# A change to a kernel

A Trainium2 kernel in Tile. Each change is traced through the code before it is run; then its result is given, and at the end why.

## The inputs

From the reference program:

~~~python
D_MODEL = 1024
BATCH = 1
SEQ = 256
DEPTH = 2
HEAD_DIM = 64
MLA_HEADS = 6
MLA_NOPE = 64
MLA_ROPE = 32
MLA_V = 64
MLA_Q_RANK = 256
MLA_KV_RANK = 128
ROPE_THETA = 10000.0
MLA_Q_BLOCK = 128
MOBA_HEADS = 6
MOBA_BLOCK = 256
MOBA_TOPK = 3
MOBA_Q_CHUNK = 32
DIL_PATTERNS = ((128, 1), (512, 4), (2048, 16))
DIL_GROUP_HEADS = 4
DIL_HEADS = DIL_GROUP_HEADS * len(DIL_PATTERNS)
N_ALIBI = DIL_HEADS + MOBA_HEADS
N_BRANCHES = 3
D_FF = 2816
NORM_EPS = 1e-6
NEG_INF = -1e30
MLA_IN = MLA_Q_RANK + MLA_KV_RANK + MLA_ROPE
MOBA_IN = 3 * MOBA_HEADS * HEAD_DIM
DIL_IN = 3 * DIL_HEADS * HEAD_DIM
GATE_IN = N_BRANCHES * D_MODEL
IN_COLS = MLA_IN + MOBA_IN + DIL_IN + GATE_IN
MLA_OUT = MLA_HEADS * MLA_V
MOBA_OUT = MOBA_HEADS * HEAD_DIM
DIL_OUT = DIL_GROUP_HEADS * HEAD_DIM
CHUNK = 64
Q_BLOCK = 128
LN_EPS = 1e-5
DEEPNORM_ALPHA = (2 * DEPTH) ** 0.25
DEEPNORM_BETA = (8 * DEPTH) ** -0.25
FFN_RES = 0.5
H_A = 8
HD_A = 64
ROT_A = HD_A // 4
ROPE_THETA_2 = 500000.0
H_B = 16
def setup_inputs(seed=0):
    out = dict(first_inputs(seed))
    for name, value in second_inputs(seed + 1).items():
        if name != "x":
            out[name + "_2"] = value
    return out
def setup_inputs(seed=0):
    import zlib
    import numpy as np
    out = dict(_drawn_inputs(seed))
    spreads = {}
    factors = {'ffn1_norm': 8.0,
     'mix_norm': 8.0,
     'q_norm': 8.0,
     'kv_norm': 8.0,
     'ffn2_norm': 8.0,
     'final_norm': 19.848,
     'gate_bias_2': 8.0,
     'diff_lambda_2': 6.29,
     'diff_subln_g_2': 33.563,
     'ssm_conv_b_2': 8.0,
     'ssm_A_log_2': 28.864,
     'ssm_D_2': 29.92,
     'ssm_norm_g_2': 26.24}
    for name, (base, spread) in spreads.items():
        noise = np.random.default_rng([zlib.crc32(name.encode()), seed]).standard_normal(out[name].shape)
        drawn = base * np.exp(spread * noise) if base else spread * noise
        out[name] = jnp.asarray(drawn.astype(out[name].dtype))
    for name, factor in factors.items():
        out[name] = (out[name] * factor).astype(out[name].dtype)
    return out
~~~

## The kernel

This version passes the check below. Parts that the changes do not touch are left out, as marked.

~~~python
import itertools
import math
from collections import deque
from contextlib import ExitStack
import numpy as np
import concourse.bass as bass
import concourse.tile as tile
from concourse import mybir
F32 = mybir.dt.float32
F32R = mybir.dt.float32r
I32 = mybir.dt.int32
AF = mybir.ActivationFunctionType
OP = mybir.AluOpType
AX = mybir.AxisListType
S, D, FF = 256, 1024, 2816
KD = D // 128
NCHK = FF // 256
BIG = 1e30
ROOT2 = (2 * 2) ** 0.25
SLOPES = [float(np.float32(2.0) ** np.float32(-8.0 * (i + 1) / 18)) for i in range(18)]
EXPLN = "natural_log_exp_and_others"
def constants():
    p = np.arange(128)
    q = np.arange(256)
    glob = {"ident": np.eye(128)}
    inv = np.float32(10000.0) ** (-np.arange(0, 32, 2, dtype=np.float32) / np.float32(32))
    ang = q.astype(np.float32)[:, None] * inv[None]
    inv2 = np.float32(500000.0) ** (-np.arange(8, dtype=np.float32) * np.float32(2.0) / np.float32(16))
    ang2 = q.astype(np.float32)[:, None] * inv2[None]
    for t in range(2):
        a, b = ang[128 * t:128 * t + 128], ang2[128 * t:128 * t + 128]
        glob[f"rope1_{t}"] = np.concatenate([np.cos(a), np.sin(a)], 1)
        glob[f"rope2_{t}"] = np.concatenate([np.cos(b), np.sin(b)], 1)
    qs = np.zeros((128, 9))
    for j in range(3):
        for o in range(2):
# ... lines 37 to 41 left out
    def table(f):
        d = np.concatenate([p[:, None] - p[None], p[:, None] + 128 - q[None]], 1)
        qq = np.concatenate([np.broadcast_to(p[:, None], (128, 128)),
                             np.broadcast_to(p[:, None] + 128, (128, 256))], 1)
        ok, val = f(d, qq - d, qq)
        return np.where(ok, val, -BIG)
    m1 = {
        "mla": table(lambda d, k, qq: (d >= 0, 0.0 * d)),
        "moba": table(lambda d, k, qq: (d >= 0, -1.0 * d)),
        "dil0": table(lambda d, k, qq: ((d >= 0) & (d <= 128), -1.0 * d)),
        "dil1": table(lambda d, k, qq: ((d >= 0) & (d % 4 == 0), -1.0 * d)),
        "dil2": table(lambda d, k, qq: ((d >= 0) & (d % 16 == 0), -1.0 * d)),
    }
    same = (p[:, None] // 64) == (p[None] // 64)
    zt = np.concatenate([np.where(p[:, None] < q[None], 0, -BIG),
                         np.where(p[:, None] < p[None], 0, -BIG)], 1)
    m2 = {
        "diff": table(lambda d, k, qq: (k // 64 <= qq // 64, 0.0 * d)),
        "upto": (p[:, None] <= p[None]) & same,
        "after": (p[:, None] > p[None]) & same,
        "chunk0": np.broadcast_to(p[:, None] < 64, (128, 128)),
        "chunk1": np.broadcast_to(p[:, None] >= 64, (128, 128)),
        "from": p[:, None] >= p[None],
        "ones": np.ones((128, 128)),
        "strict": zt,
    }
    res = {}
    for name, parts in (("glob", glob), ("m1", m1), ("m2", m2)):
        at, o = {}, 0
        for k, v in parts.items():
            at[k] = (o, v.shape[1])
            o += v.shape[1]
        res[name] = (np.ascontiguousarray(np.concatenate([np.asarray(v, np.float32) for v in parts.values()], 1)), at)
    return res
CONST = constants()
class Sub:
    def __init__(self, key, H, L):
        self.key, self.H, self.L = key, H, L
        self.nk, self.ncol = H.shape[1], H.shape[2]
class Weights:
    RAW, HL, JOB = 3, 6, 512
    def __init__(self, tc, ctx):
        self.nc, self.tc = tc.nc, tc
        self.raw = ctx.enter_context(tc.tile_pool(name="raw", bufs=self.RAW))
        self.hl = ctx.enter_context(tc.tile_pool(name="hl", bufs=self.HL))
        self.todo, self.ready = deque(), deque()
        self.fence, self.fenced = (), 0
        self.side, self.rate, self.owed = None, 0.0, 0.0
    def weave(self, side, rate):
        self.side, self.rate, self.owed = side, rate, 0.0
    def finish(self):
        if self.side is not None:
            for _ in self.side:
                pass
        self.side = None
    def step(self):
        self.owed += self.rate
        while self.side is not None and self.owed >= 1.0:
            self.owed -= 1.0
            try:
                next(self.side)
            except StopIteration:
                self.side = None
    def plan(self, key, ap, ks):
        self.todo += [(key, ap, ks, j) for j in range(ap.shape[1] // ks)]
    def make(self, pool):
        key, ap, ks, j = self.todo.popleft()
        _, nk, ncol = ap.shape
        if j == 0:
            self.cur = self.raw.tile([128, 2048], F32, name="raw")
            self.nc.sync.dma_start(self.cur[:, :nk * ncol].rearrange("p (k c) -> p k c", k=nk), ap)
        n = ks * ncol
        H = pool.tile([128, 1024], F32R, name="wH")
        L = pool.tile([128, 1024], F32R, name="wL")
        with ExitStack() as es:
            if self.fenced:
                self.fenced -= 1
                for ins in self.fence:
                    es.enter_context(self.tc.issue_after(ins.ins))
            for lo in range(0, n, self.JOB):
                hi = min(n, lo + self.JOB)
                raw = self.cur[:, j * n + lo:j * n + hi]
                self.nc.scalar.copy(H[:, lo:hi], raw)
                self.nc.vector.tensor_sub(L[:, lo:hi], raw, H[:, lo:hi].bitcast(F32))
        return Sub(key, *(x[:, :n].rearrange("p (k c) -> p k c", k=ks) for x in (H, L)))
    def prefetch(self, n):
        for _ in range(n):
            if self.todo:
                self.ready.append(self.make(self.hl))
    def next(self, key, pool=None):
        self.step()
        s = self.ready.popleft() if self.ready else self.make(pool or self.hl)
        assert s.key == key, (s.key, key)
        return s
class K:
    def __init__(self, ctx, tc, T, out, phases):
        nc = self.nc = tc.nc
        self.tc, self.T, self.out, self.phases = tc, T, out, phases
        self.V, self.A, self.P = nc.vector, nc.scalar, nc.tensor
        self.gp = ctx.enter_context(tc.tile_pool(name="glob", bufs=1))
        self.small = ctx.enter_context(tc.tile_pool(name="small", bufs=6))
        self.mp = ctx.enter_context(tc.tile_pool(name="mps", bufs=4, space=bass.MemoryType.PSUM))
        self.sp = ctx.enter_context(tc.tile_pool(name="sps", bufs=4, space=bass.MemoryType.PSUM))
        self.X = [self.gp.tile([128, D], F32, name=f"X{t}") for t in range(2)]
        self.XN = [self.gp.tile([128, D], F32, name=f"XN{t}") for t in range(2)]
        self.XH = self.gp.tile([128, KD, S], F32R, name="XH")
        self.XL = self.gp.tile([128, KD, S], F32R, name="XL")
        self.G = self.gp.tile([128, D], F32, name="gain")
        self.B = self.gp.tile([128, D], F32, name="shift")
        self.load_x(0)
        self.cg = self.load_const(self.gp, "glob")[0]
        self.ident = self.cg["ident"]
        self.W = Weights(tc, ctx)
        for ph, l in phases:
            for key, ap, ks in getattr(self, "plan_" + ph)(l):
                n = ap.shape[1]
                if not self.W.todo and ks < n:
                    self.W.plan(key, ap[:, :n // 2, :], ks)
                    ap = ap[:, n // 2:, :]
                self.W.plan(key, ap, ks)
    def load_x(self, t):
        self.nc.sync.dma_start(self.X[t], self.T["x"][0, 128 * t:128 * t + 128, :])
    def load_const(self, pool, name):
        arr, at = CONST[name]
        t = pool.tile([128, arr.shape[1]], F32, name="c_" + name)
        self.nc.sync.dma_start(t, self.T["c_" + name])
        return {k: t[:, o:o + n] for k, (o, n) in at.items()}, at
    def bcast(self, dst, src):
        n = dst.shape[1]
        self.nc.sync.dma_start(dst, bass.AP(tensor=src.tensor, offset=src.offset, ap=[[0, 128], [1, n]]))
    def m(self):
        return self.mp.tile([128, 512], F32, name="m")
    def s(self):
        return self.sp.tile([128, 512], F32, name="s")
    def mm3(self, out, aH, aL, bH, bL, first, last):
        self.P.matmul(out, aH, bH, start=first, stop=False)
        self.P.matmul(out, aH, bL, start=False, stop=False)
        self.P.matmul(out, aL, bH, start=False, stop=last)
    def split(self, H, L, src):
        a = self.A.copy(H, src)
        return a, self.V.tensor_sub(L, src, H.bitcast(F32))
    def rstd(self, vh, n=1):
        V = self.V
        y = self.small.tile([128, n], F32, name="nw_y")
        w = self.small.tile([128, n], F32, name="nw_w")
# ... lines 187 to 195 left out
    def norm_vec(self, t, acc, coef, kind):
        V, A = self.V, self.A
        X, XN = self.X[t], self.XN[t]
        if kind.startswith("rms"):
            ss = self.small.tile([128, 2], F32, name="ss")
# ... lines 201 to 205 left out
            vh = self.small.tile([128, 1], F32, name="vh")
# ... lines 207 to 213 left out
        else:
            st = self.small.tile([128, 2, 6], F32, name="bst")
            mv = self.small.tile([128, 2], F32, name="bmv")
# ... lines 217 to 221 left out
            vh = self.small.tile([128, 1], F32, name="vh")
# ... lines 223 to 232 left out
    def norm_pe(self, t):
        for n in range(2):
            ps = self.s()
            for j in range(4):
                k = 4 * n + j
                self.P.transpose(ps[:, 128 * j:128 * j + 128], self.XN[t][:, 128 * k:128 * k + 128], self.ident)
            ts = slice(128 * t, 128 * t + 128)
            last = self.split(self.XH[:, 4 * n:4 * n + 4, ts], self.XL[:, 4 * n:4 * n + 4, ts],
                              ps.rearrange("p (k c) -> p k c", k=4))
        return last
    def x(self, k, t):
        ts = slice(128 * t, 128 * t + 128)
        return self.XH[:, k, ts], self.XL[:, k, ts]
    def load_norm(self, i):
        g, b = self.norms[i][1:]
        self.bcast(self.G, g)
        if b is not None:
            self.bcast(self.B, b)
    def tail(self, units, i, coef):
        kind = self.norms[i][0]
        self.W.prefetch(4)
        for t in range(2):
            for f in units(t):
                f()
            self.norm_vec(t, self.acc[t], coef, kind)
            if t == 0 and kind != "ln_out":
                self.norm_pe(t)
    def carry(self):
        self.W.fence = self.norm_pe(1)
        self.W.fenced = 4
    def ffn_aps(self, ph, l):
        T = self.T
        if ph in ("f1", "f2"):
            n = "ffn1" if ph == "f1" else "ffn2"
            return T[n + "_w_gate"][l], T[n + "_w_up"][l], T[n + "_w_down"][l]
        n = "ffn1" if ph == "g1" else "ffn2"
        w = T[n + "_w_in_2"][l]
        return w[:, :FF], w[:, FF:], T[n + "_w_out_2"][l]
    def plan_ffn(self, ph, l):
        g, u, d = self.ffn_aps(ph, l)
        g, u, d = (w.rearrange("(k p) c -> p k c", p=128) for w in (g, u, d))
        p = []
        for c in range(NCHK):
            p.append(("G", g[:, :, 256 * c:256 * c + 256], 4))
            p.append(("U", u[:, :, 256 * c:256 * c + 256], 4))
            if c:
                p.append(("D", d[:, 2 * c - 2:2 * c, :], 1))
        p.append(("D", d[:, 2 * NCHK - 2:, :], 1))
        return p
    def plan_f1(self, l): return self.plan_ffn("f1", l)
    def plan_f2(self, l): return self.plan_ffn("f2", l)
    def plan_g1(self, l): return self.plan_ffn("g1", l)
    def plan_g2(self, l): return self.plan_ffn("g2", l)
    def ffn(self, i, l):
        W, A, V = self.W, self.A, self.V
        es = ExitStack()
        hp = es.enter_context(self.tc.tile_pool(name="ffn", bufs=3))
        tp = es.enter_context(self.tc.tile_pool(name="tail", bufs=4))
        HT = {}
        def hidden(ps):
            sl = hp.tile([128, 256], F32, name="sl")
            A.activation(sl, ps[:, :256], AF.Silu)
            V.tensor_mul(sl, sl, ps[:, 256:])
            return sl
        def hbuf(c):
            HT[c] = (hp.tile([128, 2, S], F32R, name="hH"), hp.tile([128, 2, S], F32R, name="hL"))
# ... lines 299 to 313 left out
        for t in range(2):
# ... lines 315 to 317 left out
            ts = slice(128 * t, 128 * t + 128)
            self.split(HT[0][0][:, :, ts], HT[0][1][:, :, ts], ps[:, :256].rearrange("p (f c) -> p f c", f=2))
        self.acc = [[self.m() for _ in range(2)] for _ in range(2)]
        def down(c, w, f, t, n):
            ts = slice(128 * t, 128 * t + 128)
            ns = slice(512 * n, 512 * n + 512)
            self.mm3(self.acc[t][n], HT[c][0][:, f, ts], HT[c][1][:, f, ts], w.H[:, 0, ns], w.L[:, 0, ns],
                     c == 0 and f == 0, c == NCHK - 1 and f == 1)
        for c in range(1, NCHK):
# ... lines 327 to 337 left out
            for f in range(2):
                h = hidden(ps[f])
                self.split(HT[c][0][:, f, :], HT[c][1][:, f, :], h)
            if c < NCHK - 1:
                for f in range(2):
# ... lines 343 to 349 left out
        def units(t):
            jn = [(j, n) for n in range(2) for j in range(4)]
            return [lambda j=j, n=n: down(NCHK - 2 + j // 2, ws[j], j % 2, t, n) for j, n in jn]
        self.tail(units, i, 0.5)
        es.close()
    def att_scores(self, wp, q, k, tab, slope, tag="P", nm=None):
        ps = self.s()
        self.P.matmul(ps[:, :128], q[:, :128], k[:, :128], start=True, stop=True)
        self.P.matmul(ps[:, 128:384], q[:, 128:], k, start=True, stop=True)
        P = wp.tile([128, 384], F32, name=tag)
        if nm is None:
            nm = self.small.tile([128, 4], F32, name="nm", bufs=12)
        for t, c in ((0, slice(0, 128)), (1, slice(128, 384))):
            self.V.tensor_tensor_reduce(P[:, c], ps[:, c], tab[:, c], -slope, 3e38, OP.add, OP.min, nm[:, t:t + 1])
            self.A.activation(P[:, c], P[:, c], AF.Exp, bias=nm[:, t:t + 1], scale=-1.0, accum_out=nm[:, 2 + t:3 + t])
        return P, nm
    def att_T(self, wp, P):
        ps = self.s()
        for b in range(3):
            self.P.transpose(ps[:, 128 * b:128 * b + 128], P[:, 128 * b:128 * b + 128], self.ident)
        PT = wp.tile([128, 384], F32, name="PT")
        self.A.copy(PT, ps[:, :384])
        return PT
    def att_pv(self, o, PT, v, first=True, last=True):
        self.P.matmul(o, v[0], PT[:, :256], start=first, stop=False)
        self.P.matmul(o[:, 128:], v[1], PT[:, 256:384], start=False, stop=last)
    def heads(self, wp, heads, OT):
        for j, (q, k, v, tab, slope) in enumerate(heads):
            P, nm = self.att_scores(wp, q, k, tab, slope)
            r = self.small.tile([128, 2], F32, name="rden")
# ... lines 380 to 382 left out
            PT = self.att_T(wp, P)
# ... lines 384 to 390 left out
    def dilated(self, wp, heads, OT):
        V, A = self.V, self.A
        for j in range(4):
            nms = self.small.tile([128, 3, 4], F32, name="nm3", bufs=2)
# ... lines 395 to 398 left out
            mn = self.small.tile([128, 2], F32, name="mn")
            V.tensor_tensor(mn, nms[:, 0, :2], nms[:, 1, :2], op=OP.min)
            V.tensor_tensor(mn, mn, nms[:, 2, :2], op=OP.min)
            w = self.small.tile([128, 3, 2], F32, name="wg", bufs=2)
            V.tensor_sub(w, mn[:, None, :].to_broadcast([128, 3, 2]), nms[:, :, :2])
            A.activation(w, w, AF.Exp)
            d = self.small.tile([128, 3, 2], F32, name="dg", bufs=2)
# ... lines 406 to 408 left out
            V.reciprocal(mn, mn)
            V.tensor_mul(w, w, mn[:, None, :].to_broadcast([128, 3, 2]))
            if j % 2 == 0:
                o = self.s()
            b = 64 * (j % 2)
            for g in range(3):
                P = Ps[g]
                V.tensor_scalar(P[:, :128], P[:, :128], w[:, g, 0:1], None, op0=OP.mult)
                V.tensor_scalar(P[:, 128:], P[:, 128:], w[:, g, 1:2], None, op0=OP.mult)
                self.att_pv(o[b:b + 64, :256], self.att_T(wp, P), heads[j][g][2], g == 0, g == 2)
            if j % 2:
                c = OT[2] + j // 2
                self.split(OT[0][:, c, :], OT[1][:, c, :], o[:, :256])
    def project_T(self, key, n, evac):
        for j in range(n):
            ps = [self.m() for _ in range(2)]
            for a in range(2):
                w = self.W.next(key)
                for f in range(2):
                    for kk in range(4):
                        k = 4 * a + kk
                        fs = slice(128 * f, 128 * f + 128)
                        self.mm3(ps[f][:, :S], w.H[:, kk, fs], w.L[:, kk, fs], self.XH[:, k, :], self.XL[:, k, :],
                                 k == 0, k == 7)
            for f in range(2):
                evac(2 * j + f, ps[f][:, :S])
    def project(self, key, nsub, evac, tiles_first=False):
        ps = [self.m(), self.m()]
        if tiles_first:
# ... lines 438 to 451 left out
    def project_part(self, ps, w, a, t):
        for kk in range(w.nk):
            k = w.nk * a + kk
            self.mm3(ps[:, :w.ncol], *self.x(k, t), w.H[:, kk, :], w.L[:, kk, :], k == 0, k == KD - 1)
    def project_out(self, i, key):
        W = self.W
        self.acc = [[self.m(), self.m()] for _ in range(2)]
        ws = [W.next(key) for _ in range(4)]
        def one(t, k, n, w):
            ns = slice(512 * n, 512 * n + 512)
            self.mm3(self.acc[t][n], *self.x(k, t), w.H[:, 0, ns], w.L[:, 0, ns], k == 0, k == KD - 1)
        for t in range(2):
            for k in range(4):
                for n in range(2):
                    one(t, k, n, ws[k])
        self.load_norm(i)
        es = ExitStack()
        tp = es.enter_context(self.tc.tile_pool(name="tail", bufs=4))
        ws = [W.next(key, tp) for _ in range(4)]
        self.tail(lambda t: [lambda k=k, n=n: one(t, 4 + k, n, ws[k]) for n in range(2) for k in range(4)], i, 1.0)
        es.close()
    def branch(self, key, OT, c0, rows, bank, last, gate, merged):
        W, V = self.W, self.V
        acc = [[bank(), bank()] for _ in range(2)]
        def one(t, r, n, w):
            ts, ns = slice(128 * t, 128 * t + 128), slice(512 * n, 512 * n + 512)
            self.mm3(acc[t][n], OT[0][:, c0 + r, ts], OT[1][:, c0 + r, ts], w.H[:, 0, ns], w.L[:, 0, ns],
                     r == 0, r == rows - 1)
        def fold(t, n):
            ns = slice(512 * n, 512 * n + 512)
            if merged is gate:
                V.tensor_mul(gate[t][:, ns], gate[t][:, ns], acc[t][n])
            else:
                V.tensor_mul(gate[t][:, ns], gate[t][:, ns], acc[t][n])
                out = self.XN[t] if last else merged[t]
                V.tensor_add(out[:, ns], merged[t][:, ns], gate[t][:, ns])
        k = min(rows, 4) if last else 0
        for r in range(rows - k):
            w = W.next(key)
# ... lines 491 to 505 left out
    def plan_m1(self, l):
        T = self.T
# ... lines 508 to 536 left out
    def mix1(self, i, l):
        T, W, A, V = self.T, self.W, self.A, self.V
        es = ExitStack()
        pool = es.enter_context(self.tc.tile_pool(name="m1", bufs=1))
        wp = es.enter_context(self.tc.tile_pool(name="m1w", bufs=4))
        tab = self.load_const(pool, "m1")[0]
        OH = pool.tile([128, 8, S], F32R, name="OH")
        OL = pool.tile([128, 8, S], F32R, name="OL")
        mT = pool.tile([128, 6, S], F32, name="mT")
        mv = [pool.tile([128, 384], F32, name=f"mv{t}") for t in range(2)]
        dT = pool.tile([128, 12, S], F32, name="dT")
        dv = [pool.tile([128, 768], F32, name=f"dv{t}") for t in range(2)]
        les = ExitStack()
        lp = les.enter_context(self.tc.tile_pool(name="mla", bufs=1))
        ng = lp.tile([128, 384], F32, name="ng")
# ... lines 552 to 554 left out
        cH = lp.tile([128, 3, S], F32R, name="cH")
        cL = lp.tile([128, 3, S], F32R, name="cL")
        qT = lp.tile([96, 6, S], F32, name="qT")
        kT = lp.tile([96, 6, S], F32, name="kT")
        lv = [lp.tile([128, 384], F32, name=f"lv{t}") for t in range(2)]
        qn = [lp.tile([128, 6, 96], F32, name=f"qn{t}") for t in range(2)]
        kn = [self.XN[t][:, 416:992].rearrange("p (h c) -> p h c", h=6) for t in range(2)]
        rt = lp.tile([128, 2, 6, 16], F32, name="rt")
        def rope(dst, src, t, n):
            cs = self.cg[f"rope1_{t}"]
            cos = cs[:, None, 0:16].to_broadcast([128, n, 16])
            sin = cs[:, None, 16:32].to_broadcast([128, n, 16])
            a, b = rt[:, 0, :n, :], rt[:, 1, :n, :]
            V.tensor_mul(a, src[:, :, 16:32], sin)
            V.tensor_mul(b, src[:, :, 0:16], sin)
            V.tensor_mul(dst[:, :, 0:16], src[:, :, 0:16], cos)
            V.tensor_mul(dst[:, :, 16:32], src[:, :, 16:32], cos)
            V.tensor_sub(dst[:, :, 0:16], dst[:, :, 0:16], a)
            V.tensor_add(dst[:, :, 16:32], dst[:, :, 16:32], b)
        def evac_c(t, ps):
            A.copy(c[t], ps)
        def ranks():
            for t in range(2):
                ss = self.small.tile([128, 2], F32, name="ss")
# ... lines 579 to 586 left out
                rope(kn[t][:, 0:1, 64:96], kr, t, 1)
                V.tensor_copy(kn[t][:, 1:6, 64:96], kn[t][:, 0:1, 64:96].to_broadcast([128, 5, 32]))
            for t in range(2):
                ps = self.s()
                for k in range(3):
                    self.P.transpose(ps[:, 128 * k:128 * k + 128], c[t][:, 128 * k:128 * k + 128], self.ident)
                ts = slice(128 * t, 128 * t + 128)
                self.split(cH[:, :, ts], cL[:, :, ts], ps[:, :384].rearrange("p (k c) -> p k c", k=3))
        def mla_T():
            for t in range(2):
                rope(qn[t][:, :, 64:96], qn[t][:, :, 64:96], t, 6)
            for src, dst in ((qn, qT), (kn, kT)):
                for h in range(0, 6, 2):
                    ps = self.s()
                    for a in range(2):
                        for t in range(2):
                            o = 256 * a + 128 * t
                            self.P.transpose(ps[:96, o:o + 128], src[t][:, h + a, :], self.ident)
                    A.copy(dst[:, h:h + 2, :], ps[:96, :].rearrange("p (h c) -> p h c", h=2))
        self.project("C", 4, evac_c, True)
        ranks()
        def evac_scaled(dst, q, col):
            def f(j, ps):
                if j < q:
                    A.activation(dst[:, j, :], ps, AF.Copy, scale=self.cg["qs"][:, col + j:col + j + 1])
                else:
                    A.copy(dst[:, j, :], ps)
            return f
        self.project_T("MT", 3, evac_scaled(mT, 3, 0))
        self.project("MV", 4, lambda t, ps: A.copy(mv[t], ps))
        uq = [W.next("UQ"), W.next("UQ")]
        for t in range(2):
# ... lines 619 to 626 left out
        for t in range(2):
            ts = slice(128 * t, 128 * t + 128)
            for n in range(2):
                ps = self.m()
                ns = slice(384 * n, 384 * n + 384)
                self.mm3(ps[:, :384], cH[:, 2, ts], cL[:, 2, ts], w.H[:, 0, ns], w.L[:, 0, ns], True, True)
                pv = ps[:, :384].rearrange("p (h c) -> p h c", h=3)
                A.copy(kn[t][:, 3 * n:3 * n + 3, 0:64], pv[:, :, 0:64])
                V.tensor_copy(lv[t][:, 192 * n:192 * n + 192].rearrange("p (h c) -> p h c", h=3), pv[:, :, 64:128])
        def pair(T_, j0, h):
            b = 64 * (h % 2)
            return T_[b:b + 64, j0 + h // 2, :]
        def cols(v, h):
            return [v[t][:, 64 * h:64 * h + 64] for t in range(2)]
        mla_T()
        self.heads(wp, [(qT[:, h, :], kT[:, h, :], cols(lv, h), tab["mla"], 1.0) for h in range(6)], (OH, OL, 0))
        self.heads(wp, [(pair(mT, 0, h), pair(mT, 3, h), cols(mv, h), tab["moba"], SLOPES[12 + h]) for h in range(6)], (OH, OL, 3))
        self.project_T("DT", 6, evac_scaled(dT, 6, 3))
        for n in range(2):
            self.project("DV", 4, lambda t, ps, n=n: A.copy(dv[t][:, 384 * n:384 * n + 384], ps))
        les.close()
        gp = es.enter_context(self.tc.tile_pool(name="m1g", bufs=1))
        gate = [[gp.tile([128, D], F32, name=f"g{b}{t}") for t in range(2)] for b in range(3)]
        self.dilated(wp, [[(pair(dT, 0, 4 * g + j), pair(dT, 6, 4 * g + j), cols(dv, 4 * g + j), tab[f"dil{g}"], SLOPES[4 * g + j])
                                    for g in range(3)] for j in range(4)], (OH, OL, 6))
        for n in range(6):
            b, h = n // 2, n % 2
            self.project("GT", 4, lambda t, ps: A.copy(gate[b][t][:, 512 * h:512 * h + 512], ps))
        for b in range(3):
            for t in range(2):
                A.activation(gate[b][t], gate[b][t], AF.Sigmoid)
        self.branch("BR", (OH, OL), 0, 3, self.s, False, gate[0], gate[0])
        self.branch("BR", (OH, OL), 3, 3, self.m, False, gate[1], gate[0])
        self.branch("BR", (OH, OL), 6, 2, self.s, True, gate[2], gate[0])
        es.close()
        self.project_out(i, "WO")
    SEG = {"qa": 0, "ka": 1024, "va": 2048, "z": 3072, "xbc": 4096, "dt": 5632, "qc": 5648, "kc": 6672, "vc": 7696, "g": 8720}
    STICK, STICK_RATE = ("V0", "Q0", "Q1", "V1", "Q2", "Q3"), 0.7
    def plan_m2(self, l):
        T = self.T
        w = T["w_mix_in_2"][l].rearrange("(k p) c -> p k c", p=128)
        sg = self.SEG
        def nat(key, c0, n):
            return [(key, w[:, 4 * a:4 * a + 4, c0 + 512 * j:c0 + 512 * j + 512], 2) for j in range(n) for a in range(2)]
        def tr(key, c0, n):
            return [(key, w[:, :, c0 + 256 * j:c0 + 256 * j + 256], 4) for j in range(n)]
        def br(r):
            b = T["w_branch_2"][l][r].rearrange("(k p) c -> p k c", p=128)
            return [("BR", b[:, 2 * a:2 * a + 2, :], 1) for a in range(4)]
        o = T["w_mix_out_2"][l].rearrange("(k p) c -> p k c", p=128)
        return (nat("Z", sg["z"], 2) + tr("XBC", sg["xbc"], 6) + [("DT", w[:, :, sg["dt"]:sg["dt"] + 16], 8)]
                + nat("QA", sg["qa"], 2) + nat("KA", sg["ka"], 2) + nat("VA", sg["va"], 2)
                + nat("GT", sg["g"] + 1024, 2) + br(1) + nat("GT", sg["g"], 2) + br(0)
                + [x for c in self.STICK for x in (
                    nat("VC", sg["vc"] + 512 * int(c[1]), 1) if c[0] == "V" else
                    tr("QC", sg["qc"] + 256 * int(c[1]), 1) + tr("KC", sg["kc"] + 256 * int(c[1]), 1))]
                + nat("GT", sg["g"] + 2048, 2) + br(2)
                + [("WO", o[:, 2 * a:2 * a + 2, :], 1) for a in range(4)])
    def mix2(self, i, l):
        T, W, A, V, P = self.T, self.W, self.A, self.V, self.P
        lam_init = 0.8 - 0.6 * math.exp(-0.3 * l)
        es = ExitStack()
        pool = es.enter_context(self.tc.tile_pool(name="m2", bufs=1))
        tab = self.load_const(pool, "m2")[0]
        OH = pool.tile([128, 8, S], F32R, name="OH")
        OL = pool.tile([128, 8, S], F32R, name="OL")
        des = ExitStack()
        dp = des.enter_context(self.tc.tile_pool(name="m2d", bufs=1))
        qaT = dp.tile([128, 8, S], F32, name="qaT")
        kaT = dp.tile([128, 8, S], F32, name="kaT")
        va = [dp.tile([128, 1024], F32, name=f"va{t}") for t in range(2)]
        ses = ExitStack()
        mp = ses.enter_context(self.tc.tile_pool(name="m2s", bufs=1))
        mw = ses.enter_context(self.tc.tile_pool(name="m2sw", bufs=2))
        bc = mp.tile([128, 4, S], F32, name="bc")
        cv = [qaT[:, j, :] if j < 8 else bc[:, j - 8, :] for j in range(12)]
        xs = self.XN
        Bn = [mp.tile([128, 2, 128], F32, name=f"Bn{t}") for t in range(2)]
        z = [mp.tile([128, 1024], F32, name=f"z{t}") for t in range(2)]
        dtT = kaT[:16, 0:4, :]
        dta = [mp.tile([128, 2, 16], F32, name=f"dta{t}") for t in range(2)]
        dpar = mp.tile([16, 2], F32, name="dpar")
        Dbc = mp.tile([128, 16], F32, name="Dbc")
        ngb = mp.tile([128, 1024], F32, name="ngb")
# ... lines 711 to 715 left out
        def evac_z(n):
            def f(t, ps):
                A.activation(z[t][:, 512 * n:512 * n + 512], ps, AF.Silu)
            return f
        def evac_x(j, ps):
            A.activation(cv[j], ps, AF.Identity, bias=cpar[:, j, 4:5], scale=cpar[:, j, 3:4])
            for w in (2, 1, 0):
                o = 3 - w
                V.scalar_tensor_tensor(cv[j][:, o:], ps[:, :S - o], cpar[:, j, w:w + 1], cv[j][:, o:], op0=OP.mult, op1=OP.add)
            A.activation(cv[j], cv[j], AF.Silu)
            if j % 2:
                x_T(j - 1)
        def x_T(j):
            if j >= 10:
                return
            ps = self.s()
            for t in range(2):
                for a in range(2):
                    P.transpose(ps[:, 256 * t + 128 * a:256 * t + 128 * a + 128], cv[j + a][:, 128 * t:128 * t + 128], self.ident)
            for t in range(2):
                dst = xs[t][:, 128 * j:128 * j + 256] if j < 8 else Bn[t].rearrange("p g c -> p (g c)")
                A.copy(dst, ps[:, 256 * t:256 * t + 256])
        def steps():
            self.A.preload_act_table_set(EXPLN)
# ... lines 740 to 762 left out
        def ssd():
            Hs = None
            for t in range(2):
# ... lines 766 to 768 left out
                for a, m in enumerate(("after", "upto", "chunk0", "chunk1")):
                    P.matmul(ps[:, 16 * a:16 * a + 16], tab[m], an, start=True, stop=True)
                cb = self.s()
                for g in range(2):
                    P.matmul(cb[:, 128 * g:128 * g + 128], cv[8 + g][:, ts], cv[10 + g][:, ts], start=True, stop=True)
                dec = mw.tile([128, 4, 16], F32, name="dec")
                A.activation(dec, ps[:, :64].rearrange("p (a h) -> p a h", a=4), AF.Exp)
                cbm = mw.tile([128, 2, 128], F32, name="cbm", bufs=1)
                V.tensor_mul(cbm, cb[:, :256].rearrange("p (g c) -> p g c", g=2), tab["upto"][:, None, :].to_broadcast([128, 2, 128]))
                xdt = mw.tile([128, 16, 64], F32, name="xdt", bufs=1)
                x3 = xs[t].rearrange("p (h c) -> p h c", h=16)
                V.tensor_mul(xdt, x3, dt[:, :, None].to_broadcast([128, 16, 64]))
                xde = mw.tile([128, 16, 64], F32, name="xde", bufs=1)
                V.tensor_mul(xde, xdt, dec[:, 0, :, None].to_broadcast([128, 16, 64]))
                ss = self.small.tile([128, 2], F32, name="ss")
                yield
                for g in range(2):
                    gs = slice(512 * g, 512 * g + 512)
                    hs = slice(8 * g, 8 * g + 8)
                    yd = self.s()
                    Ms = []
                    for q in range(2):
                        h0 = 8 * g + 4 * q
                        Ah = mw.tile([128, 4, 128], F32, name="Ah")
                        V.tensor_mul(Ah, tab["after"][:, None, :].to_broadcast([128, 4, 128]),
                                     an[:, h0:h0 + 4, None].to_broadcast([128, 4, 128]))
                        dps = self.s()
                        for h in range(4):
                            P.matmul(dps[:, 128 * h:128 * h + 128], Ah[:, h, :], tab["upto"], start=True, stop=True)
                        A.activation(Ah, dps.rearrange("p (h c) -> p h c", h=4), AF.Exp)
                        V.tensor_mul(Ah, Ah, cbm[:, g:g + 1, :].to_broadcast([128, 4, 128]))
                        Ms.append(Ah)
                        yield
                    st = []
                    for c in range(2):
                        if t and c:
                            break
                        sps = self.s()
                        P.matmul(sps, Bn[t][64 * c:64 * c + 64, g, :], xde[64 * c:64 * c + 64, hs, :].rearrange("p h c -> p (h c)"),
                                 start=True, stop=True)
                        st.append(sps)
                    yo = self.s()
                    if t == 0:
                        H1 = mw.tile([128, 8, 64], F32, name=f"H{g}")
                        V.tensor_copy(H1, st[0].rearrange("p (h c) -> p h c", h=8))
                        H[g] = H1
                    else:
                        P.matmul(yo[:64, :], cv[10 + g][:, 128:192], H[g].rearrange("p h c -> p (h c)"), start=True, stop=True)
                        H1 = mw.tile([128, 8, 64], F32, name=f"H{g}")
                        V.tensor_mul(H1, H[g], dec[:, 2, hs, None].to_broadcast([128, 8, 64]))
                        V.tensor_add(H1, H1, st[0].rearrange("p (h c) -> p h c", h=8))
                        H[g] = H1
                    for q in range(2):
                        for h in range(4):
                            hh = 8 * g + 4 * q + h
                            P.matmul(yd[:, 64 * (4 * q + h):64 * (4 * q + h) + 64], Ms[q][:, h, :], xdt[:, hh, :], start=True, stop=True)
                    c = 2 * t + 1
                    P.matmul(yo[64:, :], cv[10 + g][:, 64 * c:64 * c + 64], H[g].rearrange("p h c -> p (h c)"), start=True, stop=True)
                    if t == 0:
                        H2 = mw.tile([128, 8, 64], F32, name=f"H{g}")
                        V.tensor_mul(H2, H[g], dec[:, 3, hs, None].to_broadcast([128, 8, 64]))
                        V.tensor_add(H2, H2, st[1].rearrange("p (h c) -> p h c", h=8))
                        H[g] = H2
                    yield
                    y = x3[:, hs, :]
                    V.tensor_mul(y, y, Dbc[:, hs, None].to_broadcast([128, 8, 64]))
                    V.tensor_add(y, y, yd.rearrange("p (h c) -> p h c", h=8))
                    b = 0 if t else 64
                    tmp = Ms[0].rearrange("p h c -> p (h c)").rearrange("p (h c) -> p h c", h=8)
                    V.tensor_mul(tmp[b:], yo[b:].rearrange("p (h c) -> p h c", h=8), dec[b:, 1, hs, None].to_broadcast([128 - b, 8, 64]))
                    V.tensor_add(y[b:], y[b:], tmp[b:])
                    V.tensor_mul(xs[t][:, gs], xs[t][:, gs], z[t][:, gs])
# ... lines 841 to 847 left out
                for n in range(2):
                    ps = self.s()
                    for k in range(4):
                        P.transpose(ps[:, 128 * k:128 * k + 128], xs[t][:, 512 * n + 128 * k:512 * n + 128 * k + 128], self.ident)
                    self.split(OH[:, 4 * n:4 * n + 4, ts], OL[:, 4 * n:4 * n + 4, ts], ps.rearrange("p (k c) -> p k c", k=4))
                yield
        H = {}
        def rope_T(nat, dst, n, t):
            cs = self.cg[f"rope2_{t}"]
            cos = cs[:, None, 0:8].to_broadcast([128, 8, 8])
            sin = cs[:, None, 8:16].to_broadcast([128, 8, 8])
            v = nat.rearrange("p (h c) -> p h c", h=8)
            tmp = mw.tile([128, 2, 8, 8], F32, name="rt2")
# ... lines 861 to 869 left out
            for k in range(4):
                P.transpose(ps[:, 128 * k:128 * k + 128], nat[:, 128 * k:128 * k + 128], self.ident)
            A.copy(dst[:, 4 * n:4 * n + 4, 128 * t:128 * t + 128], ps.rearrange("p (k c) -> p k c", k=4))
        def evac_qk(dst, n, scale):
            def f(t, ps):
                nat = mw.tile([128, 512], F32, name="nat", bufs=2)
                A.mul(nat, ps, scale)
                rope_T(nat, dst, n, t)
            return f
        def diff(On, sq, lam):
            for j in range(8):
                (P0, n0), (P1, n1) = [
                    self.att_scores(wp, qaT[64 * m:64 * m + 64, j, :], kaT[64 * m:64 * m + 64, j, :], tab["diff"], 1.0, f"P{m}")
                    for m in range(2)]
                r = self.small.tile([128, 4], F32, name="rd")
# ... lines 885 to 890 left out
                PT = self.att_T(wp, P0)
                o = self.s()
                hs = slice(128 * j, 128 * j + 128)
                P.matmul(o[:, :128], PT[:, :128], va[0][:, hs], start=True, stop=True)
                P.matmul(o[:, 128:256], PT[:, 128:256], va[0][:, hs], start=True, stop=False)
                P.matmul(o[:, 128:256], PT[:, 256:384], va[1][:, hs], start=False, stop=True)
                for t in range(2):
                    A.activation(On[t][:, hs], o[:, 128 * t:128 * t + 128], AF.Square, accum_out=sq[:, t, j:j + 1])
                    A.copy(On[t][:, hs], o[:, 128 * t:128 * t + 128])
                yield
            s2 = sq.rearrange("p t h -> p (t h)")
            V.tensor_scalar(s2, s2, 0.5 / 128, 0.5e-5, op0=OP.mult, op1=OP.add)
            r = self.rstd(s2, 16)
            for t in range(2):
                for h in range(8):
                    hs = slice(128 * h, 128 * h + 128)
                    V.tensor_scalar(On[t][:, hs], On[t][:, hs], r[:, 8 * t + h:8 * t + h + 1], None, op0=OP.mult)
        def diff_T(On, lng):
            for t in range(2):
                for n in range(2):
                    ps = self.s()
                    for k in range(4):
                        hs = slice(512 * n + 128 * k, 512 * n + 128 * k + 128)
                        P.transpose(ps[:, 128 * k:128 * k + 128], On[t][:, hs], self.ident)
                    ts = slice(128 * t, 128 * t + 128)
                    p3 = ps.rearrange("p (k c) -> p k c", k=4)
                    oh, ol = OH[:, 4 * n:4 * n + 4, ts], OL[:, 4 * n:4 * n + 4, ts]
                    A.activation(oh, p3, AF.Copy, scale=lng)
                    V.scalar_tensor_tensor(ol, p3, lng, oh.bitcast(F32), op0=OP.mult, op1=OP.subtract)
        def stick(wk, qcT, kcT, vc):
            for j in range(16):
                b = 64 * (j % 2)
                q, k = qcT[b:b + 64, j // 2, :], kcT[b:b + 64, j // 2, :]
                ps = self.s()
                P.matmul(ps[:, :256], k[:, :128], q, start=True, stop=True)
                P.matmul(ps[:, 256:384], k[:, 128:], q[:, 128:], start=True, stop=True)
                zm = wk.tile([128, 384], F32, name="zm", bufs=4)
                V.tensor_add(zm, ps[:, :384], tab["strict"])
                sp = wk.tile([128, 384], F32, name="sp", bufs=3)
                A.activation(sp, zm, AF.Abs)
                A.activation(sp, sp, AF.Exp, scale=-1.0)
                A.activation(sp, sp, AF.Ln, bias=1.0)
                V.scalar_tensor_tensor(sp, zm, 0.0, sp, op0=OP.max, op1=OP.add)
                cs = self.s()
                P.matmul(cs[:, :256], tab["from"], sp[:, :256], start=True, stop=False)
                P.matmul(cs[:, 128:256], tab["ones"], sp[:, 256:], start=False, stop=True)
                P.matmul(cs[:, 256:384], tab["from"], sp[:, 256:], start=True, stop=True)
                V.tensor_sub(zm, zm, cs[:, :384])
                self.last_exp = A.activation(zm, zm, AF.Exp)
                if j % 2 == 0:
                    o = self.s()
                self.att_pv(o[b:b + 64, :256], zm, [vc[t][:, 64 * j:64 * j + 64] for t in range(2)])
                if j % 2:
                    self.split(OH[:, j // 2, :], OL[:, j // 2, :], o[:, :256])
                yield
        def evac_dt(ps):
            A.activation(dtT[:, 0, :], ps, AF.Identity, bias=dpar[:, 0:1])
        self.bcast(ngb, T["ssm_norm_g_2"][l])
        self.project("Z", 4, evac_z(0), True)
        self.project("Z", 4, evac_z(1))
        self.project_T("XBC", 6, evac_x)
        w = W.next("DT")
        ps = self.m()
        for k in range(KD):
            self.mm3(ps[:16, :S], w.H[:, k, :], w.L[:, k, :], self.XH[:, k, :], self.XL[:, k, :], k == 0, k == KD - 1)
        evac_dt(ps[:16, :S])
        steps()
        W.weave(ssd(), 0.8)
        for n in range(2):
# ... lines 960 to 962 left out
        for n in range(2):
            self.project("VA", 4, lambda t, ps: A.copy(va[t][:, 512 * n:512 * n + 512], ps))
        W.finish()
        ses.close()
        aes = ExitStack()
        ap_ = aes.enter_context(self.tc.tile_pool(name="m2a", bufs=1))
        bias = ap_.tile([128, 1024], F32, name="gb")
        gate = [[ap_.tile([128, D], F32, name=f"g{b}{t}") for t in range(2)] for b in range(2)]
        On = self.XN
        sq = ap_.tile([128, 2, 8], F32, name="sq")
        lng = ap_.tile([128, 1], F32, name="lng")
# ... lines 974 to 976 left out
        def gates(b, dst):
            self.bcast(bias, T["gate_bias_2"][l][b])
            for n in range(2):
                ns = slice(512 * n, 512 * n + 512)
                self.project("GT", 4, lambda t, ps: V.tensor_add(dst[t][:, ns], ps, bias[:, ns]))
            for t in range(2):
                A.activation(dst[t], dst[t], AF.Sigmoid)
        wes = ExitStack()
        wp = wes.enter_context(self.tc.tile_pool(name="m2w", bufs=3))
        W.weave(diff(On, sq, self.lam[:, l:l + 1]), 0.5)
        gates(1, gate[0])
        self.branch("BR", (OH, OL), 0, 8, self.m, False, gate[0], gate[0])
        W.finish()
        diff_T(On, lng)
        gates(0, gate[1])
        self.branch("BR", (OH, OL), 0, 8, self.m, False, gate[1], gate[0])
        wes.close()
        ck = ExitStack()
        cp = ck.enter_context(self.tc.tile_pool(name="m2c", bufs=1))
        qcT = cp.tile([128, 8, S], F32, name="qcT")
        kcT = qaT
        vc = va
        def evac_c(dst, j0, scale):
            def f(j, ps):
                A.mul(dst[:, j0 + j, :], ps, scale)
            return f
        self.tc.keep_in_program_order(A.preload_act_table_set(EXPLN))
        sticks = stick(cp, qcT, kcT, vc)
        done, heads = "", 0
        for c in self.STICK:
            j = int(c[1])
            if c[0] == "V":
                self.project("VC", 4, lambda t, ps: A.copy(vc[t][:, 512 * j:512 * j + 512], ps))
            else:
                self.project_T("QC", 1, evac_c(qcT, 2 * j, 0.125))
                self.project_T("KC", 1, evac_c(kcT, 2 * j, 1.0))
            done += c
            n = 4 * min(done.count("Q"), 2 * done.count("V"))
            W.side = itertools.chain(*([W.side] if W.side else []), itertools.islice(sticks, n - heads))
            W.rate, heads = self.STICK_RATE, n
        self.bcast(bias, T["gate_bias_2"][l][2])
        for n in range(2):
            ns = slice(512 * n, 512 * n + 512)
            self.project("GT", 4, lambda t, ps: V.tensor_add(gate[1][t][:, ns], ps, bias[:, ns]))
        W.finish()
        with self.tc.issue_after(self.last_exp.ins):
            for t in range(2):
                A.activation(gate[1][t], gate[1][t], AF.Sigmoid)
        self.branch("BR", (OH, OL), 0, 8, self.s, True, gate[1], gate[0])
        ck.close()
        aes.close()
        des.close()
        es.close()
        self.project_out(i, "WO")
    def second_consts(self):
        T, P, V, A = self.T, self.P, self.V, self.A
        with self.tc.tile_pool(name="pre", bufs=1) as pp:
            rows = pp.tile([10, 1536], F32, name="rows")
# ... lines 1035 to 1037 left out
            lr = pp.tile([128, 2, 4, 64], F32, name="lr")
            src = T["diff_lambda_2"]
            self.nc.sync.dma_start(lr, bass.AP(tensor=src.tensor, offset=src.offset, ap=[[0, 128], [1, 512]]))
            cc = self.gp.tile([128, 12, 10], F32, name="conv")
# ... lines 1042 to 1046 left out
            self.lam = self.gp.tile([128, 2], F32, name="lam")
            d = pp.tile([128, 4, 64], F32, name="ld")
            s4 = pp.tile([128, 4], F32, name="ls")
# ... lines 1050 to 1058 left out
    def build(self):
        T = self.T
# ... lines 1061 to 1092 left out
ALL = [(p, l) for l in range(2) for p in ("f1", "m1", "f2")] + [(p, l) for l in range(2) for p in ("g1", "m2", "g2")]
def body(tc, T, out, phases=ALL):
    with ExitStack() as ctx:
        K(ctx, tc, T, out, phases).build()
_INS = [
# ... lines 1098 to 1104 left out
def kernel(**inputs):
    import concourse.bacc as bacc
    from concourse.bass_utils import run_bass_kernel_spmd
    nc = bacc.Bacc("TRN2", target_bir_lowering=False, num_devices=1)
    given = {name: np.ascontiguousarray(inputs[name]) for name in _INS}
    given.update({"c_" + k: v[0] for k, v in CONST.items()})
    arrays, T = {}, {}
    for name, a in given.items():
        arrays[f"in_{name}_dram"] = a
        T[name] = nc.dram_tensor(f"in_{name}_dram", a.shape, mybir.dt.from_np(a.dtype), kind="ExternalInput").ap()
    out = nc.dram_tensor("out_0_dram", (1, S, D), F32, kind="ExternalOutput").ap()
# ... lines 1116 to 1120 left out
~~~

## The check

Each version is built for the chip and then run in the instruction-level simulator with its race detector on. The run must end, and the outputs must be finite and agree with the reference within bounds. A version can fail by a data race, a semaphore race, a deadlock, NaN or inf, wrong values, a read of memory that it has not written, or a refusal by the build. The simulator fills memory that was never written with NaN and refuses most reads of bytes that still belong to an earlier tile. Tile gives a tile its slot at its first write; tiles of one tag take their slots in the order in which the code first writes them, while other ready work may be reordered; a deadlock over slots is found when the kernel is built. The race detector takes semaphore waits and drains, with what follows from them, as order. Queue order serves between TensorE's matmuls and transposes, except in the row-tile case below; on another engine it does not order a compute instruction's write after an earlier compute instruction's read, whatever the distance. It also counts as data races, when nothing orders them, two engines on one PSUM bank and 32-partition quadrant, reads included; two matmuls from different row tiles of one tiling mode into one bank and quadrant; and two Pool instructions in which different Q7 cores both read or both write the same 16 partitions, the cores being counted from each operand's start partition. A wait on an engine's compute instruction covers its earlier compute instructions. Most reads of SBUF or PSUM bytes last written under another tensor's name are refused, padding included.

## Change 1, to the kernel above

~~~diff
--- before.py
+++ after.py
@@ -61,8 +61,7 @@
         "after": (p[:, None] > p[None]) & same,
         "chunk0": np.broadcast_to(p[:, None] < 64, (128, 128)),
         "chunk1": np.broadcast_to(p[:, None] >= 64, (128, 128)),
-        "from": p[:, None] >= p[None],
-        "ones": np.ones((128, 128)),
+        "fo": np.concatenate([p[:, None] >= p[None], np.ones((128, 128))], 1),
         "strict": zt,
     }
     res = {}
@@ -79,7 +78,7 @@
         self.key, self.H, self.L = key, H, L
         self.nk, self.ncol = H.shape[1], H.shape[2]
 class Weights:
-    RAW, HL, JOB = 3, 6, 512
+    RAW, HL, JOB = 3, 5, 512
     def __init__(self, tc, ctx):
         self.nc, self.tc = tc.nc, tc
         self.raw = ctx.enter_context(tc.tile_pool(name="raw", bufs=self.RAW))
@@ -661,7 +660,7 @@
         es.close()
         self.project_out(i, "WO")
     SEG = {"qa": 0, "ka": 1024, "va": 2048, "z": 3072, "xbc": 4096, "dt": 5632, "qc": 5648, "kc": 6672, "vc": 7696, "g": 8720}
-    STICK, STICK_RATE = ("V0", "Q0", "Q1", "V1", "Q2", "Q3"), 0.7
+    STICK, STICK_RATE = ("V0", "Q0", "Q1", "V1", "Q2", "Q3"), 0.35
     def plan_m2(self, l):
         T = self.T
         w = T["w_mix_in_2"][l].rearrange("(k p) c -> p k c", p=128)
@@ -918,30 +917,42 @@
                     A.activation(oh, p3, AF.Copy, scale=lng)
                     V.scalar_tensor_tensor(ol, p3, lng, oh.bitcast(F32), op0=OP.mult, op1=OP.subtract)
         def stick(wk, qcT, kcT, vc):
-            for j in range(16):
-                b = 64 * (j % 2)
-                q, k = qcT[b:b + 64, j // 2, :], kcT[b:b + 64, j // 2, :]
-                ps = self.s()
-                P.matmul(ps[:, :256], k[:, :128], q, start=True, stop=True)
-                P.matmul(ps[:, 256:384], k[:, 128:], q[:, 128:], start=True, stop=True)
-                zm = wk.tile([128, 384], F32, name="zm", bufs=4)
-                V.tensor_add(zm, ps[:, :384], tab["strict"])
-                sp = wk.tile([128, 384], F32, name="sp", bufs=3)
+            fo = wk.tile([128, 256], F32R, name="fo")
+            A.copy(fo, tab["fo"])
+            late = lambda x: x.rearrange("p (h c) -> p h c", h=2)[:, :, 128:]
+            for j in range(8):
+                zm = wk.tile([128, 768], F32, name="zm", bufs=3)
+                for a in range(2):
+                    q, k = qcT[64 * a:64 * a + 64, j, :], kcT[64 * a:64 * a + 64, j, :]
+                    ps = self.s()
+                    P.matmul(ps[:, :256], k[:, :128], q, start=True, stop=True)
+                    P.matmul(ps[:, 256:384], k[:, 128:], q[:, 128:], start=True, stop=True)
+                    V.tensor_add(zm[:, 256 * a:256 * a + 256], ps[:, :256], tab["strict"][:, :256])
+                    V.tensor_add(zm[:, 512 + 128 * a:640 + 128 * a], ps[:, 256:384], tab["strict"][:, 256:])
+                sp = wk.tile([128, 768], F32, name="sp", bufs=2)
+                sH = wk.tile([128, 768], F32R, name="spH", bufs=1)
+                sL = wk.tile([128, 768], F32R, name="spL", bufs=1)
                 A.activation(sp, zm, AF.Abs)
                 A.activation(sp, sp, AF.Exp, scale=-1.0)
                 A.activation(sp, sp, AF.Ln, bias=1.0)
                 V.scalar_tensor_tensor(sp, zm, 0.0, sp, op0=OP.max, op1=OP.add)
-                cs = self.s()
-                P.matmul(cs[:, :256], tab["from"], sp[:, :256], start=True, stop=False)
-                P.matmul(cs[:, 128:256], tab["ones"], sp[:, 256:], start=False, stop=True)
-                P.matmul(cs[:, 256:384], tab["from"], sp[:, 256:], start=True, stop=True)
-                V.tensor_sub(zm, zm, cs[:, :384])
+                self.split(sH, sL, sp)
+                c0, co = self.s(), self.s()
+                P.matmul(c0, fo[:, :128], sH[:, :512], start=True, stop=False)
+                P.matmul(c0, fo[:, :128], sL[:, :512], start=False, stop=False)
+                P.matmul(late(c0), fo[:, 128:], sH[:, 512:], start=False, stop=False)
+                P.matmul(late(c0), fo[:, 128:], sL[:, 512:], start=False, stop=True)
+                P.matmul(co[:, :256], fo[:, :128], sH[:, 512:], start=True, stop=False)
+                P.matmul(co[:, :256], fo[:, :128], sL[:, 512:], start=False, stop=True)
+                V.tensor_sub(zm[:, :512], zm[:, :512], c0)
+                V.tensor_sub(zm[:, 512:], zm[:, 512:], co[:, :256])
                 self.last_exp = A.activation(zm, zm, AF.Exp)
-                if j % 2 == 0:
-                    o = self.s()
-                self.att_pv(o[b:b + 64, :256], zm, [vc[t][:, 64 * j:64 * j + 64] for t in range(2)])
-                if j % 2:
-                    self.split(OH[:, j // 2, :], OL[:, j // 2, :], o[:, :256])
+                for a in range(2):
+                    hs = slice(128 * j + 64 * a, 128 * j + 64 * a + 64)
+                    ob = co[64 * a:64 * a + 64, 256:]
+                    P.matmul(ob, vc[0][:, hs], zm[:, 256 * a:256 * a + 256], start=True, stop=False)
+                    P.matmul(ob[:, 128:], vc[1][:, hs], zm[:, 512 + 128 * a:640 + 128 * a], start=False, stop=True)
+                self.split(OH[:, j, :], OL[:, j, :], co[:, 256:])
                 yield
         def evac_dt(ps):
             A.activation(dtT[:, 0, :], ps, AF.Identity, bias=dpar[:, 0:1])
@@ -1011,7 +1022,7 @@
                 self.project_T("QC", 1, evac_c(qcT, 2 * j, 0.125))
                 self.project_T("KC", 1, evac_c(kcT, 2 * j, 1.0))
             done += c
-            n = 4 * min(done.count("Q"), 2 * done.count("V"))
+            n = 2 * min(done.count("Q"), 2 * done.count("V"))
             W.side = itertools.chain(*([W.side] if W.side else []), itertools.islice(sticks, n - heads))
             W.rate, heads = self.STICK_RATE, n
         self.bcast(bias, T["gate_bias_2"][l][2])
~~~

### Trace

1. The diff, hunk by hunk.
- Hunk 1: `"from"` and `"ones"` in `m2` become one entry `"fo"` of 256 columns; `c_m2` keeps its width.
- Hunk 2: `HL` goes from 6 to 5: tags `wH` and `wL` in pool `hl`, 4096 B a slot.
- Hunk 3: `STICK_RATE` goes from 0.7 to 0.35.
- Hunk 4: `stick` runs 8 head pairs. New tiles in `m2c`: `fo`, `spH`, `spL` (F32R); `zm` and `sp` grow to 768 columns. PSUM tag `s` (4 slots): two `ps`, `c0`, `co`.
- Hunk 5: `n = 2 * min(...)`.

2. Trip count and inputs. Over V0, Q0, Q1, V1, Q2, Q3, `n` is 0, 2, 4, 4, 6, 8, equal to `range(8)`. Each Q writes `qcT` and `kcT` at `2 * j` and `2 * j + 1`. Trip j reads `qcT[.., j, :]` and `vc[t][:, 128j:128j+128]`. Trips 0 to 3 read columns below 512 (V0). Trips 4 to 7 are released at Q2 and Q3, after V1. `W.side` is extended only after the project calls return, so each read is traced after its writer. At rate 0.35 some trips remain, and `W.finish()` runs them before `issue_after(self.last_exp.ins)`.

3. `fo`. `A.copy(fo, tab["fo"])` writes all 256 columns at the first `next`, before any matmul reads them. The values 0 and 1 survive rounding to F32R. A ScalarE copy into an F32R tile is the same form as `self.A.copy(H, src)` in `split`. Other readers of the two removed keys would lie in left-out lines; the printed lines show none.

4. Layout of `zm`. Head a, key block 0, 256 queries goes to `256a:256a+256`. Key block 1, queries 128 to 255, goes to `512+128a:640+128a`, that is 512:640 and 640:768. All 768 columns are written before `A.activation(sp, zm, AF.Abs)`. `strict[:, :256]` and `strict[:, 256:]` match the two halves of `zt`. `split(sH, sL, sp)` fills both tiles whole.

5. Bank `c0`. The first matmul has `start=True` over 512 columns, one bank, and sets every bit. The second adds. `late(c0)` has shape [128, 2, 128] at columns 128:256 and 384:512, the late queries of heads 0 and 1. The moving operand `sH[:, 512:]` is 256 elements in the order head 0, head 1, which is the order in which the output pattern walks. Both `late` matmuls have `start=False` onto set bits and add `ones` times block 1, as `cs[:, 128:256]` did. The step of 256 stays inside the partition's row. Is a 3-D output beside a 2-D moving operand accepted? The element counts agree at 256; the Trainium skill, "PSUM — Partial Sum Buffer", describes strided outputs setting bits only on their own columns, and does not say whether the ranks must match. This stays a build risk.

6. Bank `co`, trip j in order.
- TensorE: `co[:, :256]` start, then add.
- VectorE: `V.tensor_sub(zm[:, 512:], zm[:, 512:], co[:, :256])` reads it.
- ScalarE: Exp over all of `zm`.
- TensorE: `ob = co[0:64, 256:]`, then `co[64:128, 256:]`.
Can the later writes to `co[.., 256:]` meet the VectorE read in the same bank? They read `zm`, so they wait on Exp, which waits on that `tensor_sub`; the chain of waits closes it. `start=True` on `ob` clears bits only in quadrants 0 and 1 (a=0) or 2 and 3 (a=1), and the first group has ended. `ob[:, 128:]` adds onto columns 384:512, just set. All six matmuls into `co` contract over 128 partitions, so no two row tiles share the bank. The 64-row score matmuls for a=0 and a=1 each take their own `ps`.

7. Reading `co`. `self.split(OH[:, j, :], OL[:, j, :], co[:, 256:])` reads 128 partitions by 256 columns, all written by the two heads. ScalarE copies, and VectorE's subtract reads `H`, so it waits for the copy and the two engines are apart on the bank. The earlier VectorE read is ordered before the copy through step 6. `OH[:, j, :]` holds head 2j in partitions 0:64 and head 2j+1 in 64:128, as before.

8. Slots of tag `s`. A trip takes four tiles: `ps`(0), `ps`(1), `c0`, `co`, first written in that order. Each `ps` is released after its two adds, `c0` after its subtract, `co` after the split. None lives past the `yield`; the old `o` did. The next trip's `ps`(0) waits at most on instructions of earlier trips. `spH` and `spL` with one slot: trip j+1's split waits for trip j's six matmuls, which need nothing from trip j+1. `zm` (3) and `sp` (2) release inside their own trip. No cycle forms here.

9. `HL = 5`. How many `wH` slots must be live at once?
- `project_out`: `tail` of the earlier phase is long done; `ws = [W.next(key) for _ in range(4)]` holds 4, and the second four come from `tp`. `tail` calls `prefetch(4)`; those tiles take the fifth slot and three slots of the first four, whose readers `one(t, k, n, ws[k])` are already traced.
- If `ready` is empty at the second `W.next(key, tp)`, all four use `tp`. In `ffn` the tail's `ws` is formed in left-out lines; `tp` is opened with 4 slots there.
- `project_T` holds one `w` at a time. `uq` holds 2.
- `branch` with `last` sets `k = min(rows, 4)`, so at most 4 are held.
Tiles prefetched in `tail` are read only after it, in the next phase. If 4 are parked in `hl` while the tail's own weights sit in `tp`, 4 of 5 are used. Program order is then a valid order for the printed lines. The deciding lines of `ffn`, `project` (`tiles_first`, `nsub` 4) and `branch` are left out; a set of 6 held at once there would deadlock, and no printed line shows more than 4.

10. SBUF. Old `m2c` work tiles: `zm` 4×1536 + `sp` 3×1536 = 10752 B. New: `zm` 3×3072 = 9216, `sp` 2×3072 = 6144, `spH` and `spL` 6144, `fo` 1024; total 22528 B, growth 11776 B. `hl` gives back 8192 B, net +3584 B. Live during `stick`: glob X 8192, XN 8192, XH and XL 16384, G and B 8192; raw 24576; hl 40960; m2 `c_m2` 1536×4 = 6144 plus OH and OL 16384; m2d 24576; m2a 4096 + 16384 + about 100; m2c 8192 + 22528. The sum is about 204900 B. `c_glob` adds at least (128+96+9)×4 = 932 B, `conv` 480 B, and `small` a few KiB at 32 B padding: roughly 60 to 80 slots, about 2.5 to 4 KiB. That gives about 209 to 210.5 KB against about 212992 B (208 KiB, the Trainium skill, "SBUF — State Buffer"). Left-out tiles keep the total from being formed exactly; the margin is near 2.5 to 4 KB. As a cross-check, the passing `diff` phase held `m2w` (P0, P1, PT: 9×1536 = 13824 B) and its `stick` phase stood at this total less 3584 B.

11. Values. The cumulative sums use exact 0/1 weights times H + L, which restores near fp32 precision. Masked entries: `zm` is −1e30, `Abs` 1e30, `Exp` 0, `Ln(1)` 0, `max` with 0 gives 0, so `sp` is 0 and H and L are 0. The final Exp gives 0, all finite.

12. Weighing. No fault is certain on the printed lines. Risks in order of meeting: the build could refuse for space (a margin of a few KB) or for the strided F32R matmul output; it could find a slot deadlock from `HL = 5` in left-out lines. The riskiest new access is the write to `co[.., 256:]` beside VectorE's read of `co[:, :256]`, closed by `self.last_exp = A.activation(zm, zm, AF.Exp)` standing between them. The forecast is a pass.

Verdict before the run: it passes the check (chance of passing: 72 in 100).

### Result

The version passed the check.

## Why change 1 passed

A near version failed with a data race:

~~~text
PsumBankConflict: PSUM bank conflict (core 0): PE WRITE(s_18378) and the earlier PE WRITE(s_18378) both use PSUM bank 6, partitions 0-31, and nothing orders them: the earlier instruction is PE instruction #10949 and engine PE is only synchronized with PE instructions through #10936. PSUM collision: two Tensor Engine matmuls from different row tiles (stationary operands at SBUF partitions 0 and 64, tiling mode 64x128) write the same PSUM bank quadrant (partitions 0-127 and 0-127) without ordering. The PE array runs different row tiles of one tiling mode concurrently; on trn2 this is NRT error 1004 (PSUM_COLLISION) at 4 or more fp32 columns per matmul and silently wrong sums at 1-2 columns.
[cut]
~~~

From that version to this one:

~~~diff
--- before.py
+++ after.py
@@ -922,13 +922,12 @@
             late = lambda x: x.rearrange("p (h c) -> p h c", h=2)[:, :, 128:]
             for j in range(8):
-                p0, p1 = self.s(), self.s()
+                zm = wk.tile([128, 768], F32, name="zm", bufs=3)
                 for a in range(2):
                     q, k = qcT[64 * a:64 * a + 64, j, :], kcT[64 * a:64 * a + 64, j, :]
-                    P.matmul(p0[:, 256 * a:256 * a + 256], k[:, :128], q, start=True, stop=True)
-                    P.matmul(p1[:, 128 * a:128 * a + 128], k[:, 128:], q[:, 128:], start=True, stop=True)
-                zm = wk.tile([128, 768], F32, name="zm", bufs=3)
-                for c, n, ps, m in ((0, 256, p0, tab["strict"][:, :256]), (512, 128, p1, tab["strict"][:, 256:])):
-                    V.tensor_add(zm[:, c:c + 2 * n].rearrange("p (h c) -> p h c", h=2),
-                                 ps[:, :2 * n].rearrange("p (h c) -> p h c", h=2), m[:, None, :].to_broadcast([128, 2, n]))
+                    ps = self.s()
+                    P.matmul(ps[:, :256], k[:, :128], q, start=True, stop=True)
+                    P.matmul(ps[:, 256:384], k[:, 128:], q[:, 128:], start=True, stop=True)
+                    V.tensor_add(zm[:, 256 * a:256 * a + 256], ps[:, :256], tab["strict"][:, :256])
+                    V.tensor_add(zm[:, 512 + 128 * a:640 + 128 * a], ps[:, 256:384], tab["strict"][:, 256:])
                 sp = wk.tile([128, 768], F32, name="sp", bufs=2)
                 sH = wk.tile([128, 768], F32R, name="spH", bufs=1)
@@ -939,21 +938,20 @@
                 V.scalar_tensor_tensor(sp, zm, 0.0, sp, op0=OP.max, op1=OP.add)
                 self.split(sH, sL, sp)
-                c0 = self.s()
+                c0, co = self.s(), self.s()
                 P.matmul(c0, fo[:, :128], sH[:, :512], start=True, stop=False)
                 P.matmul(c0, fo[:, :128], sL[:, :512], start=False, stop=False)
                 P.matmul(late(c0), fo[:, 128:], sH[:, 512:], start=False, stop=False)
                 P.matmul(late(c0), fo[:, 128:], sL[:, 512:], start=False, stop=True)
-                P.matmul(p1[:, 256:], fo[:, :128], sH[:, 512:], start=True, stop=False)
-                P.matmul(p1[:, 256:], fo[:, :128], sL[:, 512:], start=False, stop=True)
+                P.matmul(co[:, :256], fo[:, :128], sH[:, 512:], start=True, stop=False)
+                P.matmul(co[:, :256], fo[:, :128], sL[:, 512:], start=False, stop=True)
                 V.tensor_sub(zm[:, :512], zm[:, :512], c0)
-                V.tensor_sub(zm[:, 512:], zm[:, 512:], p1[:, 256:])
+                V.tensor_sub(zm[:, 512:], zm[:, 512:], co[:, :256])
                 self.last_exp = A.activation(zm, zm, AF.Exp)
-                o = self.s()
                 for a in range(2):
                     hs = slice(128 * j + 64 * a, 128 * j + 64 * a + 64)
-                    ob = o[64 * a:64 * a + 64, :256]
+                    ob = co[64 * a:64 * a + 64, 256:]
                     P.matmul(ob, vc[0][:, hs], zm[:, 256 * a:256 * a + 256], start=True, stop=False)
                     P.matmul(ob[:, 128:], vc[1][:, hs], zm[:, 512 + 128 * a:640 + 128 * a], start=False, stop=True)
-                self.split(OH[:, j, :], OL[:, j, :], o[:, :256])
+                self.split(OH[:, j, :], OL[:, j, :], co[:, 256:])
                 yield
         def evac_dt(ps):
~~~

The exposed place is the score matmuls, now two heads a trip. Head a's stationary operand comes from `kcT[64 * a:64 * a + 64, j, :]`, so a=0 starts at partition 0 and a=1 at partition 64: two row tiles. The rule stands in the message and in the Trainium skill, "PSUM — Partial Sum Buffer", and the two agree: different row tiles of one tiling mode may not write one bank and quadrant at once, queue order does not separate them, and neither makes an exception for disjoint columns.

The near version took `p0, p1 = self.s(), self.s()` outside the head loop. Both heads wrote `p0[:, 256 * a:256 * a + 256]`, columns 0:256 and 256:512 of one bank on all 128 partitions, and likewise `p1`. That fits the message's "stationary operands at SBUF partitions 0 and 64, tiling mode 64x128". It names only `s_18378`, so the pair is likely the two `p0` writes, which come first.

Here `ps = self.s()` inside `for a in range(2)` gives each head its own tile, hence its own bank or a slot reused only after its readers finish. The earlier kernel had the same protection, one `ps` per head. The writes to `co[64 * a:64 * a + 64, 256:]` contract over 128 partitions into different quadrants, after Exp. The chip is not run.

The trace in hindsight. Step 6 decided it: "each take their own `ps`". Step 2 is false at "At rate 0.35 some trips remain". `W.finish()` does not reset `owed`, and `step` goes on adding to it while `side` is None. With four `W.next` calls in each `project` of `nsub` 4, `owed` is about 10 when the first trips are released, so each released group runs whole at the following `W.next`, and none is left for `W.finish()`. The order of reads after writers in step 2 still holds. Step 9 leaves "If `ready` is empty at the second `W.next(key, tp)`, all four use `tp`" as an open condition, which is true as put; the build found no deadlock with 5 slots. Step 11 says "H and L are 0" of masked entries, and for those it holds. Steps 3, 9 and 10 rested on left-out lines, and step 10's size for `small` was a guess. The result settles the strided `late(c0)` output, the SBUF fit and `HL` = 5 for the build and the simulator.

To carry over. When a change merges two heads that lie at partitions 0:64 and 64:128 into one loop trip, check that matmuls whose stationary operands start at different partitions write separate PSUM tiles.
